# A change to a kernel

A Trainium2 kernel in raw Bass. Each change is traced through the code before it is run; then its result is given, and at the end why.

## The inputs

From the reference program:

~~~python
D_MODEL = 1024
BATCH = 1
SEQ = 256
DEPTH = 1
CHUNK = 64
CONV_A_GROUPS = 8
CONV_A_GROUP_DIM = D_MODEL // 16
CONV_A_DIM = CONV_A_GROUPS * CONV_A_GROUP_DIM
CONV_A_WIDTH = 3
DN_HEADS = 4
DN_HEAD_DIM = D_MODEL // 8
DN_DIM = DN_HEADS * DN_HEAD_DIM
DN_CONV_WIDTH = 4
MIX_DIM = CONV_A_DIM + DN_DIM
IN_PROJ_DIM = 3 * CONV_A_DIM + 4 * DN_DIM + 2 * DN_HEADS
N_GROUPS = 4
EXPERTS_PER_GROUP = 8
N_EXPERTS = N_GROUPS * EXPERTS_PER_GROUP
TOP_K = 2
EXPERT_FF = D_MODEL // 2
MOE_BLOCK = 128
EPS = 1e-6
DEPTH_2 = 2
N_EVEN = (DEPTH_2 + 1) // 2
N_ODD = DEPTH_2 // 2
RET_HEADS = 4
RET_DV = D_MODEL // 2 // RET_HEADS
RET_DK = RET_DV
ROPE_BASE = 10000.0
GLA_HEADS = 4
GLA_DV = D_MODEL // 2 // GLA_HEADS
GLA_DK = GLA_DV // 2
GLA_RANK = 16
GLA_TAU = 16.0
AB_IN = sum(AB_SIZES)
HGRN_DK = 128
HGRN_HEADS = D_MODEL // HGRN_DK
HGRN_DV = D_MODEL // HGRN_HEADS
C_IN = 4 * D_MODEL
D_FF = ((8 * D_MODEL // 3 + 255) // 256) * 256
N_EXPERTS_2 = 8
_drawn_inputs = setup_inputs
def setup_inputs(seed=0):
    out = dict(first_inputs(seed))
    for name, value in second_inputs(seed + 1).items():
        if name != "x":
            out[name + "_2"] = value
    return out
def setup_inputs(seed=0):
    import zlib
    import numpy as np
    out = dict(_drawn_inputs(seed))
    spreads = {}
    factors = {'norm_mix_g_2': 2.91,
     'norm_ffn_g_2': 9.13,
     'final_norm_g_2': 8.076,
     'gla_b_a2_2': 4.074,
     'ret_norm_g_2': 22.853,
     'gla_norm_g_2': 8.0,
     'hgrn_lb_logits_2': 8.0,
     'hgrn_norm_g_2': 30.417}
    for name, (base, spread) in spreads.items():
        noise = np.random.default_rng([zlib.crc32(name.encode()), seed]).standard_normal(out[name].shape)
        drawn = base * np.exp(spread * noise) if base else spread * noise
        out[name] = __import__('jax').numpy.asarray(drawn.astype(out[name].dtype))
    for name, factor in factors.items():
        out[name] = (out[name] * factor).astype(out[name].dtype)
    return out
~~~

## The kernel

This version passes the check below. Parts that the changes do not touch are left out, as marked.

~~~python
from contextlib import ExitStack
import concourse.bass as bass
from concourse import mybir
import numpy as np
F32 = mybir.dt.float32
F32R = mybir.dt.float32r
I32 = mybir.dt.int32
ALU = mybir.AluOpType
ACT = mybir.ActivationFunctionType
AX_X = mybir.AxisListType.X
EXP_LN = "natural_log_exp_and_others"
P = 128
T = 256
NT = T // P
D = 1024
KC = D // P
# ... lines 17 to 21 left out
HALF = PIECE // 2
# ... lines 23 to 25 left out
LOADS2 = ([("g", 0, k) for k in range(8)] + [("u", 0, k) for k in range(8)] + [("g", 1, k) for k in range(8)]
# ... lines 27 to 33 left out
C_EYE, C_GROUP, C_CAUSAL, C_BEFORE, C_IOTA, C_ROT = (n * P for n in range(6))
# ... lines 35 to 41 left out
ITEMS = ((0, 96), (5, 64), (1, 96), (2, 96), (6, 64), (3, 96), (7, 64), (4, 96))
# ... lines 43 to 61 left out
def constants():
# ... lines 63 to 74 left out
    for h in range(H4):
        rel = (f - p).astype(np.float32)
        c[:, C_RET + h * P:C_RET + (h + 1) * P] = np.where(same & (p <= f), np.exp(np.minimum(rel, P) * LOG_GAMMA[h]), 0)
        c[:, C_RETQ + h * CH:C_RETQ + (h + 1) * CH] = np.exp((np.arange(CH, dtype=np.float32) + 1) * LOG_GAMMA[h])
        c[:, C_RETK + h] = np.exp((CH - 1.0 - np.arange(P) % CH) * LOG_GAMMA[h])
    c[:, C_HALF] = np.arange(P) < CH
    c[:, C_HALF + 1] = np.arange(P) >= CH
    c[:, C_FREQ] = np.float32(10000.0) ** (-(np.arange(P) % 64 * 2).astype(np.float32) / 128)
    c[:, C_DESC:C_DESC + 32] = 32 - np.arange(32)
    c[:, C_KEY:C_KEY + 8] = np.where(np.arange(8) == 0, 1e5, -np.arange(8))
    c[:, C_RANK:C_RANK + 8] = [rank for rank, _ in ITEMS]
    for n in range(MOE2_PASSES):
        c[:, C_BASE + 8 * n:C_BASE + 8 * n + 8] = [n and slots + (n - 1) * 96 for _, slots in ITEMS]
# ... lines 88 to 96 stand in the diff
    def step(self):
        self.n += 1
        return self.sem, 1
    def name(self, what):
        assert (self.label, what) not in self.found, (self.label, what)
        self.found[self.label, what] = self.n
    def at(self, what):
        return self.sem, self.known[self.label, what] if self.known else 1
    def last(self, back=0):
        return self.sem, self.n - back
def program(nc, known, A):
    found = {}
    ctx = ExitStack()
    with ctx:
        def sb(name, shape, dt=F32):
            return ctx.enter_context(nc.sbuf_tensor(name, shape, dt))
        def sem(name):
            return ctx.enter_context(nc.semaphore(name))
        def steps(label):
            return Steps(sem(label), label, known, found)
        def two_views(name, shape, cuts):
            with ExitStack() as parts:
                rounded = [parts.enter_context(nc.sbuf_tensor(f"{name}_r{n}", [P, size], F32R))
# ... lines 120 to 137 left out
        before = consts[:, C_BEFORE:C_BEFORE + P]
# ... lines 139 to 142 left out
        def carve(at, n):
            assert at + n <= ARENA
            return arena[:, at:at + n]
        def carve_r(at, n):
            part = 0
            while at >= ARENA_CUTS[part]:
                at -= ARENA_CUTS[part]
                part += 1
            assert at + n <= ARENA_CUTS[part]
            return arena_r[part][:, at:at + n]
        def bank(b, n=1):
            return psum[:, b:b + n, :].rearrange("p b c -> p (b c)")
# ... lines 155 to 164 left out
        loaded_small = sem("loaded_small")
        loaded_consts = sem("loaded_consts")
        loaded_x = [sem(f"loaded_x_{r}") for r in range(4)]
        landed = {part: [sem(f"{part}_landed_{s}") for s in range(SLOTS)]
                  for part in ("one", "two")}
        gate_up_landed = [[sem(f"moe1_gate_up_landed_{s}_{half}") for half in range(2)] for s in range(4)]
        down_landed = [sem(f"moe1_down_landed_{x}") for x in range(2)]
        loaded_positions = sem("loaded_positions")
        out_written = sem("out_written")
        stages = ("mix1", "route1", "mix2", "ffn", "hgrn", "route2", "final")
        V = {s: steps(f"{s}_vector") for s in stages}
        S = {s: steps(f"{s}_scalar") for s in stages}
        E = {s: steps(f"{s}_tensor") for s in stages}
        G = {s: steps(f"{s}_pool") for s in stages}
        moe_sems = {}
        for m in ("moe1", "moe2"):
            moe_sems[m] = {w: sem(f"{m}_{w}") for w in (
# ... lines 182 to 188 stand in the diff
        def rows(w, r0, k):
            return w[r0:r0 + k * P, :].rearrange("(k p) n -> p k n", p=P), k, D
        w_in, w_out = A["w_in"][0], A["w_out"][0]
        ab_in, ab_out = A["ab_w_in_2"][0], A["ab_w_out_2"][0]
        c_in, c_out = A["c_w_in_2"][0], A["c_w_out_2"][0]
        ffn_g, ffn_u, ffn_d = A["ffn_w_gate_2"][0], A["ffn_w_up_2"][0], A["ffn_w_down_2"][0]
        FF = ffn_g.shape[1]
        FFC = FF // 256
        ONE = [("q", cols(w_in, 1536)), ("k", cols(w_in, 2048)), ("v", cols(w_in, 2560)),
               ("a_h", cols(w_in, 0)), ("a_c", cols(w_in, 1024)), ("a_b", cols(w_in, 512)),
               ("z", cols(w_in, 3072)), ("out1_0", cols(w_out, 0)), ("out1_1", cols(w_out, 512))]
        TWO = [("bqk", cols(ab_in, 2048)), ("bv", cols(ab_in, 2560)), ("aq", cols(ab_in, 0)),
# ... lines 201 to 212 left out
        def piece(part, name):
# ... lines 214 to 216 left out
            return (ring[:, slot, :], landed[part][slot],
                    sum(32 if x.startswith("ffn_gu") else 16 for x in before_))
# ... lines 219 to 228 left out
        C1, C2 = 32, 96
        PASSES1, PASSES2 = T // C1, -(-T // C2)
        wg1, wu1, wd1 = A["w_gate"][0], A["w_up"][0], A["w_down"][0]
        wg2, wu2, wd2 = A["moe_w_gate_2"][0], A["moe_w_up_2"][0], A["moe_w_down_2"][0]
        hi_at = 2400 + NT * D + 3584 + 768 + 560 + 1024
# ... lines 234 to 238 left out
        def moe2_landed(i, at):
            return landed2[at % SLOTS2], i * (16 * len(LOADS2) // SLOTS2) + 16 * (1 + at // SLOTS2)
# ... lines 241 to 245 left out
        def _(sp):
# ... lines 247 to 276 left out
            def send_down(w, x):
                sp.dma_start(ring[:, 4 + x, :].rearrange("p (k n) -> p k n", n=D),
# ... lines 279 to 311 left out
            def moe2_load(e, at):
                what, b, n = LOADS2[at]
                c0, Q = BLOCKS2[b]
                e = slice(e, e + 1) if isinstance(e, int) else bass.ds(e, 1)
                if what == "d":
                    quarter, half = n // 2, n % 2
                    size = Q // P * D // 2
# ... lines 319 to 331 left out
            def moe2_loads(i, e, first=0):
                for at in range(first, len(LOADS2)):
                    sp.wait_ge(moe2_used, i * len(LOADS2) + (at + 1 - SLOTS2))
# ... lines 335 to 358 left out
        def norm_scalar(act, st, waits):
# ... lines 360 to 362 left out
            nc.scalar.activation(RSTD, bank(7)[:, 0:T], ACT.Ln, bias=eps_col, scale=1.0 / D).then_inc(*s.step())
# ... lines 364 to 383 left out
        def normed(dve, st, after=lambda r: None):
# ... lines 385 to 393 left out
        def three(out, a, b, start, stop, **kw):
            (ah, al), (bh, bl) = a, b
            nc.tensor.matmul(out, ah, bh, start=start, stop=False, **kw)
            nc.tensor.matmul(out, ah, bl, start=False, stop=False, **kw)
            return nc.tensor.matmul(out, al, bh, start=False, stop=stop, **kw)
        tok = [ring_r[TOKENS][:, n * KC * T:(n + 1) * KC * T].rearrange("p (k t) -> p k t", t=T) for n in range(2)]
        w_hi = ring_r[HIS][:, :].rearrange("p (k n) -> p k n", n=512)
        def tokens_hi(act, st):
            for r in range(4):
                act.wait_ge(*V[st].at(f"h{r}"))
                nc.scalar.activation(quarter(tok[0], r), quarter(hT, r), ACT.Copy).then_inc(*S[st].step())
# ... lines 405 to 409 left out
        def tokens_lo(dve, st):
            for r in range(4):
                dve.wait_ge(*S[st].at(f"tok_hi{r}"))
                nc.vector.tensor_tensor(quarter(tok[1], r), quarter(hT, r), quarter(tok[0], r).bitcast(F32),
                                        ALU.subtract).then_inc(*V[st].step())
# ... lines 415 to 430 left out
        def weights_hi_of(act, st, part, name, quarters, before=None):
# ... lines 432 to 434 left out
            for q in quarters:
# ... lines 436 to 438 left out
                nc.scalar.activation(w_hi[:, :, c], w[:, :, c], ACT.Copy).then_inc(*S[st].step())
                S[st].name(f"{name}_hi{q}")
        def weights_lo_of(eng, steps_of, st, part, name, quarters=range(4)):
            w = ring[:, slot_of(part, name), :].rearrange("p (k n) -> p k n", n=512)
            lo = ring_r[slot_of(part, name)][:, :].rearrange("p (k n) -> p k n", n=512)
            for q in quarters:
                eng.wait_ge(*S[st].at(f"{name}_hi{q}"))
                c = slice(q * P, (q + 1) * P)
                eng.tensor_tensor(lo[:, :, c], w[:, :, c], w_hi[:, :, c].bitcast(F32), ALU.subtract)\
# ... lines 448 to 466 left out
        def project(pe, st, part, name, free, quarters=range(4)):
# ... lines 468 to 470 left out
            for q in quarters:
# ... lines 472 to 477 left out
                for k in range(KC):
                    mm = three(bank(b0 + half)[:, j * T:(j + 1) * T], (w_hi[:, k, c], lo[:, k, c]),
# ... lines 480 to 485 left out
        def project_rows(pe, st, part, name, free, quarters=range(4)):
# ... lines 487 to 489 left out
            for half in sorted({q // 2 for q in quarters}):
                pe.wait_ge(*G[st].at(f"{name}_lo{2 * half + 1}"))
                c = slice(half * 256, (half + 1) * 256)
                for t in range(NT):
# ... lines 494 to 497 left out
                    for k in range(KC):
                        mm = three(bank(b0 + t)[:, c], (tok[0][:, k, ts], tok[1][:, k, ts]),
# ... lines 500 to 762 left out
        def mixer1_scalar(act):
# ... lines 764 to 769 left out
            nc.scalar.activation(RSTD, bank(7)[:, 0:T], ACT.Ln, bias=eps_col, scale=1.0 / D).then_inc(*s.step())
# ... lines 771 to 784 left out
            def keep(name, out, func=ACT.Copy, rounded=0):
# ... lines 786 to 840 left out
            nc.scalar.activation(m1_X, bank(4, 2), ACT.Copy).then_inc(*s.step())
            s.name("X0")
            for n in range(1, len(LEVELS)):
                for half in range(2):
# ... lines 845 to 847 left out
                    nc.scalar.activation(m1_U[:, half * 512:(half + 1) * 512], bank(4 + half), ACT.Copy)\
# ... lines 849 to 851 left out
            nc.scalar.activation(m1_wT, bank(0, 2), ACT.Copy).then_inc(*s.step())
# ... lines 853 to 879 left out
        def mixer1_vector(dve):
# ... lines 881 to 937 left out
            nc.vector.tensor_tensor(gcol["kdec0"], gcol["gl"], gcol["gc"], ALU.subtract).then_inc(*v.step())
# ... lines 939 to 941 left out
            for h in range(H4):
                for t in range(NT):
                    nc.vector.tensor_scalar(inst(m1_DT, h, t), inst(bank(4, 2), h, t), ht(gcol["gc"])[:, h, t:t + 1],
                                            0.0, ALU.subtract, ALU.min).then_inc(*v.step())
# ... lines 946 to 1019 left out
            for n in range(1, len(LEVELS)):
                last = n == len(LEVELS) - 1
                for half in range(2):
                    dve.wait_ge(*e.at(f"Z{n}_{half}"))
                    c = slice(half * 512, (half + 1) * 512)
                    if not last:
                        nc.vector.tensor_tensor(m1_X[:, c], m1_X[:, c], bank(6 + half), ALU.subtract)\
                            .then_inc(*v.step())
                    nc.vector.tensor_tensor(m1_Y[:, c], m1_Y[:, c], bank(half), ALU.subtract).then_inc(*v.step())
# ... lines 1029 to 1033 left out
            for c in range(NCH):
                t, off = c // 2, (c % 2) * CH
                if c:
                    dve.wait_ge(*e.at(f"vp{c}"))
                    u = per_head(m1_u)[off:off + CH, :, t * P:(t + 1) * P]
                    nc.vector.tensor_tensor(u, u, bank(4)[off:off + CH, :].rearrange("p (h n) -> p h n", n=P),
                                            ALU.subtract).then_inc(*v.step())
# ... lines 1041 to 1073 left out
        r_hrow = carve(2400, NT * D)
        r_base = 2400 + NT * D
        o_Xg, o_silu, o_hid, o_hidT, o_y = (r_base, r_base + 1024, r_base + 1536, r_base + 2048, r_base + 2560)
        x_Xg, x_silu, x_hid, x_hidT, x_y = (carve(o_Xg, 1024), carve(o_silu, 512), carve(o_hid, 512),
                                            carve(o_hidT, 512), carve(o_y, 1024))
        r_base += 3584
        x_pick, x_share, x_shareT = (carve(r_base + 256 * n, 256) for n in range(3))
        r_base += 768
        r_base += 560
        r_work = carve(r_base, 1024)
        WARM = {"moe1": (34, 4), "moe2": (16, 4)}
        class Moe:
            def __init__(self, name, st, part, per, slots, experts, units, groups, gain, router, cell, tables):
                self.name, self.st, self.part, self.per, self.slots = name, st, part, per, slots
                self.experts, self.units, self.groups, self.gain, self.router = experts, units, groups, gain, router
                self.n_router = experts + groups
                self.iters, self.passes = experts // per, -(-T // slots)
                self.width = experts * self.passes + 2 * per
                self.cell = trips[0:1, cell:cell + 1]
                self.sem = moe_sems[name]
# ... lines 1094 to 1102 left out
        M1 = Moe("moe1", "route1", "moe1", 2, C1, NE1, 1, 4, param("ffn_g", 8), param("router1", 288), 0,
                 r_base + 1024)
        M2 = Moe("moe2", "route2", "moe2", 1, C2, NE2, 1, 0, param("ffn2_g", 8, 8), param("router2", 64), 1,
                 r_base - 560)
        def pick_first(dve, m, slots):
            dve.sem_inc(m.sem["pick_ready"], 1)
            C = m.slots
            for t in range(NT):
                for x in range(m.per):
                    at = (t * m.per + x) * C
                    ins = nc.vector.tensor_scalar(x_pick[:, at:at + C], consts[:, C_IOTA:C_IOTA + C],
                                                  slots[:, t, x:x + 1], None, ALU.is_equal)
            ins.then_inc(m.sem["pick_ready"], 1)
# ... lines 1116 to 1159 left out
        def route_scalar(act, m, waits):
# ... lines 1161 to 1166 left out
            nc.scalar.activation(rstd, bank(0)[:, 128:144], ACT.Ln, bias=eps_col, scale=1.0 / D).then_inc(*s.step())
# ... lines 1168 to 1171 left out
            for half in range(2):
                for t in range(NT):
                    act.wait_ge(*e.at(f"hrow{t}{half}"))
                    row = r_hrow[:, t * D:(t + 1) * D]
                    by_token_ = rstd[:, 8 * t:8 * t + 1]
                    if m.groups:
                        nc.scalar.activation(row.rearrange("p (k b c) -> p k b c", k=KC, b=KC)[:, :, 4 * half:4 * half + 4, :],
                                             bank(4 + 2 * t + half).rearrange("p (b c k) -> p k b c", b=4, k=KC),
                                             ACT.Copy, scale=by_token_).then_inc(*s.step())
                    else:
                        nc.scalar.activation(row[:, half * 512:half * 512 + 512], bank(4 + 2 * t + half),
                                             ACT.Copy, scale=by_token_).then_inc(*s.step())
# ... lines 1184 to 1192 left out
        def route_vector(dve, m):
# ... lines 1194 to 1199 left out
            def do(ins):
                ins.then_inc(*v.step())
# ... lines 1202 to 1219 left out
            if g:
# ... lines 1221 to 1223 left out
                nc.vector.tensor_tensor(gd, lg[:, :, 0:g], top.unsqueeze(2).to_broadcast([P, NT, g]), ALU.subtract)\
# ... lines 1225 to 1244 left out
            nc.vector.tensor_tensor(w[:, 520:522], top2, top, ALU.subtract).then_inc(*v.step())
# ... lines 1246 to 1272 left out
            if g:
                for t in range(NT):
                    do(nc.vector.scalar_tensor_tensor(m.by_pass(m.slot)[:, t], numbers.unsqueeze(2).to_broadcast([P, m.passes, n]),
                                                      -float(m.slots), g2[:, t, :].unsqueeze(1).to_broadcast([P, m.passes, n]),
# ... lines 1277 to 1279 left out
                do(nc.vector.scalar_tensor_tensor(over, numbers[:, 1:], float(m.slots),
                                                  w[:, 534:535].to_broadcast([P, m.passes - 1]), ALU.mult, ALU.is_lt))
            else:
# ... lines 1283 to 1301 left out
                for t in range(NT):
                    per_item(inner, g2[:, t, :])
                    do(nc.vector.tensor_tensor(m.by_pass(m.slot)[:, t], inner.unsqueeze(1).to_broadcast([P, m.passes, n]),
                                               base, ALU.subtract))
# ... lines 1306 to 1319 left out
        q_silu, q_hid, q_y, q_shareT = (a[0:PC, :] for a in (x_silu, x_hid, x_y, x_shareT))
        def pick_block(a, t, x, stride=PC):
            return a[:, t * stride + x * C1:t * stride + (x + 1) * C1]
        def moe_tensor(pe, m):
            sem_, per, C = m.sem, m.per, m.slots
            s, v = S[m.st], V[m.st]
            def gather(i):
                pe.wait_ge(sem_["pick_ready"], i + 2)
                pe.wait_ge(sem_["gathered_kept"], i + 1)
                for k in range(KC):
                    for t in range(NT):
                        mm = nc.tensor.matmul(bank(7)[:, k * PC:(k + 1) * PC],
                                              r_hrow[:, t * D + k * P:t * D + (k + 1) * P],
# ... lines 1333 to 1348 left out
            def share_transposed(i):
                pe.wait_ge(sem_["share_ready"], i + 2)
                pe.wait_ge(sem_["spread_added"], i * 4 + 1)
                for t in range(NT):
                    mm = nc.tensor.transpose(bank(4)[:, t * P:(t + 1) * P], x_share[:, t * P:(t + 1) * P], eye)
                mm.then_inc(sem_["shareT_done"], 1)
            def spread_back(i):
                pe.wait_ge(sem_["y_kept"], i + 1)
                pe.wait_ge(sem_["shareT_kept"], i + 2)
                for r in range(4):
# ... lines 1359 to 1364 left out
                    mm.then_inc(sem_["spread_done"], 1)
            def down(i):
# ... lines 1367 to 1371 left out
                w = [ring[:, 4 + x, :].rearrange("p (f n) -> p f n", n=D) for x in range(per)]
                for x in range(per):
                    pe.wait_ge(down_landed[x], 16 * (i + 1))
                pe.wait_ge(sem_["y_kept"], i + 1)
# ... lines 1376 to 1384 left out
            for w, first in (("up_done", 1), ("shareT_done", 2), ("spread_done", 5), ("gathered", 1),
                             ("hiddenT_done", 1), ("down_done", 1)):
                pe.sem_inc(sem_[w], first)
# ... lines 1388 to 1404 left out
        def moe_scalar(act, m):
            sem_ = m.sem
# ... lines 1407 to 1413 left out
            def keep_share(i):
                act.wait_ge(sem_["shareT_done"], i + 2)
                act.wait_ge(sem_["spread_done"], i * 4 + 1)
                nc.scalar.activation(q_shareT, bank(4)[0:PC, 0:T], ACT.Copy).then_inc(sem_["shareT_kept"], 1)
            def keep_gathered(i):
                act.wait_ge(sem_["gathered"], i + 2)
                nc.scalar.activation(q_Xg, bank(7), ACT.Copy).then_inc(sem_["gathered_kept"], 1)
            def keep_hidden(i):
                act.wait_ge(sem_["hiddenT_done"], i + 2)
                act.wait_ge(sem_["down_done"], i + 1)
                nc.scalar.activation(q_hidT.rearrange("p (f c) -> p f c", f=4),
                                     bank(6).rearrange("p (f c) -> p f c", f=4)[:, :, 0:PC], ACT.Copy)\
                    .then_inc(sem_["hiddenT_kept"], 1)
            def keep_y(i):
                act.wait_ge(sem_["down_done"], i + 2)
                act.wait_ge(sem_["spread_done"], i * 4 + 5)
                nc.scalar.activation(q_y[:, 0:512], bank(2)[0:PC, :], ACT.Copy)
                nc.scalar.activation(q_y[:, 512:1024], bank(2)[PC:2 * PC, :], ACT.Copy).then_inc(sem_["y_kept"], 1)
            def pair(i):
# ... lines 1433 to 1435 left out
                keep_y(i)
            for w, first in (("silu_done", 1), ("shareT_kept", 2), ("gathered_kept", 1), ("hiddenT_kept", 1),
                             ("y_kept", 1)):
                act.sem_inc(sem_[w], first)
# ... lines 1440 to 1448 left out
        def moe_vector(dve, m):
            sem_, per, C = m.sem, m.per, m.slots
            def pick(i):
                for t in range(NT):
                    for x in range(per):
                        at = i * per + (per + x)
                        col = slice(at, at + 1) if isinstance(at, int) else bass.ds(at, 1)
                        ins = nc.vector.tensor_scalar(pick_block(x_pick, t, x), consts[:, C_IOTA:C_IOTA + C],
                                                      m.slot[:, t, col], None, ALU.is_equal)
                ins.then_inc(sem_["pick_ready"], 1)
            def share(i):
                for t in range(NT):
                    for x in range(per):
                        col = bass.ds(i * per + x, 1)
                        ins = nc.vector.tensor_scalar(pick_block(x_share, t, x, P), consts[:, C_IOTA:C_IOTA + C],
                                                      m.slot[:, t, col], m.gate[:, t, col], ALU.is_equal, ALU.mult)
                ins.then_inc(sem_["share_ready"], 1)
# ... lines 1466 to 1472 left out
            def add_spread(i, after=lambda r: None):
                for r in range(4):
                    dve.wait_ge(sem_["spread_done"], i * 4 + r + 2)
# ... lines 1476 to 1479 left out
            for w, first in (("share_ready", 2), ("hidden_done", 1), ("spread_added", 5)):
                dve.sem_inc(sem_[w], first)
            nc.vector.memset(x_share, 0.0)
# ... lines 1483 to 1496 left out
            share(n)
            nc.vector.tensor_tensor(n_gain[:, 0:KC], param("final_g", 8), param("mix2_g", 8), ALU.mult)\
                .then_inc(*V["mix2"].step())
            weights = n_weights[:, 0:64].rearrange("p (k n) -> p k n", n=8)
            nc.vector.memset(weights[:, :, 0:4], 1.0).then_inc(*V["mix2"].step())
            nc.vector.tensor_tensor(weights[:, :, 4:8], param("final_g", 8).unsqueeze(2).to_broadcast([P, KC, 4]),
                                    param("final_g", 8).unsqueeze(2).to_broadcast([P, KC, 4]), ALU.mult)\
                .then_inc(*V["mix2"].step())
            V["mix2"].name("n_weights")
            dve.wait_ge(*V["mix2"].last())
            dve.wait_ge(sem_["spread_added"], n * 4 + 1)
            add_spread(n, lambda r: with_gain(dve, "mix2", n_gain, r, (sem_["spread_added"], n * 4 + r + 2)))
# ... lines 1509 to 1516 stand in the diff
            body(0)
            eng.wait_ge(*V[M2.st].at("trips"))
            n = M2.trip_count(eng)
            for i in range(1, LOOP_FROM):
                body(i)
            with nc.Fori(LOOP_FROM, n, engines=[eng.engine], hint_back_edge=True) as i:
                body(i)
            return n
        def column(i):
            return slice(i, i + 1) if isinstance(i, int) else bass.ds(i, 1)
        def by_row(ap, Q):
            return ap.rearrange("p (f c) -> p c f", c=Q // P)
        def by_chunk(ap, Q):
            return ap.rearrange("p (c f) -> p c f", c=Q // P)
        def moe2_tensor(pe):
            m = M2
            sem_ = m.sem
            e, s, v = E[m.st], S[m.st], V[m.st]
            def gather(i):
                C = slots_of(i)
                pe.wait_ge(sem_["pick_ready"], i + 2)
                for r in range(2):
                    for k in range(4 * r, 4 * r + 4):
                        for t in range(NT):
                            mm = nc.tensor.matmul(bank(3 + r)[:, (k % 4) * C2:(k % 4) * C2 + C],
                                                  r_hrow[:, t * D + k * P:t * D + (k + 1) * P],
                                                  x_pick[:, t * C2:t * C2 + C], start=(t == 0), stop=(t == NT - 1))
                    mm.then_inc(sem_["gathered"], 1)
            def gate_or_up(i, what, b, ks):
                Q = BLOCKS2[b][1]
                b0 = 0 if what == "g" else 3
                for k in ks:
                    at = LOADS2.index((what, b, k))
                    pe.wait_ge(*moe2_landed(i, at))
                    w = chunk(at)
                    for j in range(2):
                        for n in range(4):
                            h, a = n // 2, n % 2
                            x = k * C2 + a * MORE
                            mm = nc.tensor.matmul(bank(b0 + j)[n * MORE:(n + 1) * MORE, 0:Q], z_Xg[:, x:x + MORE],
                                                  w[:, (2 * h + j) * Q:(2 * h + j + 1) * Q],
                                                  start=(k == 0), stop=(k == KC - 1))
                    if is_large(i):
                        for q in range(4):
                            x = k * C2 + MAIN
                            mm = nc.tensor.matmul(bank(b0 + 2)[q * MORE:(q + 1) * MORE, 0:Q], z_Xg[:, x:x + MORE],
                                                  w[:, q * Q:(q + 1) * Q], start=(k == 0), stop=(k == KC - 1))
                    mm.then_inc(moe2_used, 1)
            def share_transposed(i):
                pe.wait_ge(sem_["share_ready"], i + 2)
                for t in range(NT):
# ... lines 1568 to 1584 stand in the diff
                Q = BLOCKS2[b][1]
                b0 = 3 if b == 0 else 0
                pe.wait_ge(sem_["hidden_done"], i * 2 + b + 2)
                for j in range(3 if is_large(i) else 2):
                    for c in range(Q // P):
                        mm = nc.tensor.transpose(bank(b0 + j)[:, c * P:(c + 1) * P],
                                                 z_hid[:, j * 512 + c * P:j * 512 + (c + 1) * P], eye)
                mm.then_inc(sem_["hiddenT_done"], 1)
            def down(i, b, quarters):
                Q = BLOCKS2[b][1]
                n_c = Q // P
                pe.wait_ge(sem_["hiddenT_kept"], i * 2 + b + 2)
                for q in quarters:
                    at = LOADS2.index(("d", b, 2 * q))
# ... lines 1599 to 1601 left out
                    for c in range(n_c):
                        first, last = b == 0 and q == 0 and c == 0, b == 1 and q == 3 and c == n_c - 1
                        def rows_of(half, n0, n):
                            flat = c * D + half * 512 + n0
                            size = n_c * D // 2
                            return chunk(at + flat // size)[:, flat % size:flat % size + n]
                        for tile in range(4):
                            half, a = tile // 2, tile % 2
                            x = (j * 4 + c) * P + h * MAIN + a * MORE
                            mm = nc.tensor.matmul(bank(6)[tile * MORE:(tile + 1) * MORE, :], z_hidT[:, x:x + MORE],
                                                  rows_of(half, 0, 512), start=first, stop=last)
                        if is_large(i):
                            for tile in range(4):
                                x = (8 + c) * P + q * MORE
                                mm = nc.tensor.matmul(bank(7)[tile * MORE:(tile + 1) * MORE, 0:256],
                                                      z_hidT[:, x:x + MORE],
                                                      rows_of(tile // 2, tile % 2 * 256, 256), start=first, stop=last)
                        if c == 1 and b == 0:
                            mm.then_inc(moe2_used, 1)
                    mm.then_inc(moe2_used, 1 if b == 0 else 2)
# ... lines 1622 to 1630 stand in the diff
                gate_or_up(i, "u", 0, range(8))
                pe.wait_ge(sem_["silu_done"], i * 2 + 2)
                gate_or_up(i, "g", 1, range(4))
                hidden_transposed(i, 0)
                gate_or_up(i, "g", 1, range(4, 8))
                down(i, 0, (0, 1))
                gate_or_up(i, "u", 1, range(8))
                down(i, 0, (2, 3))
                hidden_transposed(i, 1)
                gather(i + 1)
                down(i, 1, range(4))
            for w, first in (("shareT_done", 2), ("spread_done", 5), ("gathered", 1), ("hiddenT_done", 1)):
                pe.sem_inc(sem_[w], first)
# ... lines 1644 to 1652 left out
        def gate_up_used(i, what, b):
            return moe2_used, i * len(LOADS2) + LOADS2.index((what, b, KC - 1)) + 1
        def moe2_scalar(act):
            m = M2
            sem_ = m.sem
            v = V[m.st]
            def silu(i, b):
                Q = BLOCKS2[b][1]
                act.wait_ge(*gate_up_used(i, "g", b))
                act.wait_ge(sem_["hidden_done"], i * 2 + b + 1)
                for j in range(3 if is_large(i) else 2):
                    ins = nc.scalar.activation(by_chunk(z_silu[:, j * 512:j * 512 + Q], Q), by_row(bank(j)[:, 0:Q], Q),
                                               ACT.Silu)
                ins.then_inc(sem_["silu_done"], 1)
# ... lines 1667 to 1673 stand in the diff
                    act.wait_ge(sem_["gathered"], i * 2 + 2 + r)
                    kept, out = (ap.rearrange("p (k c) -> p k c", k=4)[:, :, 0:C] for ap in
                                 (z_Xg[:, r * 4 * C2:(r + 1) * 4 * C2], bank(3 + r)[:, 0:4 * C2]))
                    nc.scalar.activation(kept, out, ACT.Copy).then_inc(sem_["gathered_kept"], 1)
            def keep_hidden(i, b):
                Q = BLOCKS2[b][1]
                b0 = 3 if b == 0 else 0
                act.wait_ge(sem_["hiddenT_done"], i * 2 + b + 2)
                for j in range(3 if is_large(i) else 2):
                    ins = nc.scalar.activation(z_hidT[:, j * 512:j * 512 + Q], bank(b0 + j)[:, 0:Q], ACT.Copy)
                ins.then_inc(sem_["hiddenT_kept"], 1)
# ... lines 1685 to 1693 stand in the diff
                    keep_share(i)
                silu(i, 0)
                keep_hidden(i, 0)
                silu(i, 1)
                keep_hidden(i, 1)
                keep_gathered(i + 1)
                keep_y(i)
            for w, first in (("silu_done", 1), ("shareT_kept", 2), ("gathered_kept", 1), ("hiddenT_kept", 1),
                             ("y_kept", 1)):
                act.sem_inc(sem_[w], first)
            keep_gathered(0)
            n = moe2_items(act, item)
            keep_share(n)
            return n
        def moe2_vector(dve):
            m = M2
            sem_ = m.sem
            def pick(i):
                C = slots_of(i)
                for t in range(NT):
                    ins = nc.vector.tensor_scalar(x_pick[:, t * C2:t * C2 + C], consts[:, C_IOTA:C_IOTA + C],
                                                  m.slot[:, t, column(i + 1)], None, ALU.is_equal)
                ins.then_inc(sem_["pick_ready"], 1)
            def share(i):
                C = C2 if isinstance(i, int) and i == LOOP_FROM else slots_of(i - 1)
                dve.wait_ge(sem_["shareT_done"], i + 1)
                for t in range(NT):
                    ins = nc.vector.tensor_scalar(x_share[:, t * P:t * P + C], consts[:, C_IOTA:C_IOTA + C],
                                                  m.slot[:, t, column(i)], m.gate[:, t, column(i)],
                                                  ALU.is_equal, ALU.mult)
                ins.then_inc(sem_["share_ready"], 1)
            def hidden(i, b):
                Q = BLOCKS2[b][1]
                dve.wait_ge(sem_["silu_done"], i * 2 + b + 2)
                dve.wait_ge(*gate_up_used(i, "u", b))
                dve.wait_ge(sem_["hiddenT_done"], i * 2 + b + 1)
                for j in range(3 if is_large(i) else 2):
                    at = slice(j * 512, j * 512 + Q)
                    ins = nc.vector.tensor_tensor(by_chunk(z_hid[:, at], Q), by_chunk(z_silu[:, at], Q),
                                                  by_row(bank(3 + j)[:, 0:Q], Q), ALU.mult)
                ins.then_inc(sem_["hidden_done"], 1)
            def add_spread(i, after=lambda r: None):
                for r in range(4):
                    dve.wait_ge(sem_["spread_done"], i * 4 + r + 2)
                    x = xT[:, 2 * r:2 * r + 2, :]
# ... lines 1739 to 1769 stand in the diff
        c_qt, c_kt, c_AT = (carve(HC * n, HC) for n in (2, 3, 4))
        c_kd = [carve(HC * 5, HC), carve(HC * 6, HC)]
        c_S = [carve(HC * 7, 512), carve(HC * 7 + 512, 512)]
        y_cat = carve(HC * 8, KC * T)
        c_small = carve(HC * 20, 128)
        c_decay = c_small[:, 0:16]
        c_retk = c_small[:, 16:24]
        c_lb, c_omlb, c_kscale = c_small[:, 24:32], c_small[:, 32:40], c_small[:, 64:72]
        NL = len(LEVELS)
        c_early, c_late = (hT[:, 4 * n:4 * n + 4, :].rearrange("p k t -> p (k t)") for n in range(2))
        BANK_USES = ["r0", "r1", "r2", "kr"] + [f"r{n}" for n in range(3, NL + 1)]
        class Gated:
# ... lines 1782 to 1848 left out
        def gated_scalar_rows(act, x):
            s = S[x.st]
            for b in range(x.N // 512):
                act.wait_ge(*E[x.st].at(f"{x.tag}kr{b}"))
                for half in range(2):
                    nc.scalar.activation(c_kd[half][:, b * 512:(b + 1) * 512], bank(bank_of("kr") + b), ACT.Copy,
                                         scale=consts[:, C_HALF + half:C_HALF + half + 1]).then_inc(*s.step())
            s.name(x.tag + "kd")
        def gated_difference(dve, x, n):
# ... lines 1858 to 1862 left out
            nc.vector.tensor_tensor(older(w, size), edge, older(x.g, size), ALU.subtract).then_inc(*v.step())
            nc.vector.tensor_tensor(newer(w, size), newer(x.g, size), edge, ALU.subtract).then_inc(*v.step())
# ... lines 1865 to 1870 left out
        def gated_vector_round(dve, x, n):
# ... lines 1872 to 1877 left out
            if n == 0:
                chunks = x.g.rearrange("p (b i) -> p b i", i=CH)
                nc.vector.tensor_tensor(x.kl.rearrange("p (b i) -> p b i", i=CH),
                                        chunks[:, :, CH - 1:CH].to_broadcast([P, x.N // CH, CH]), chunks,
                                        ALU.subtract).then_inc(*v.step())
# ... lines 1883 to 2027 left out
        def keep_banks(act, st, name, names, base, out, func=ACT.Copy, scale=1.0, parts=range(2)):
            e, s = E[st], S[st]
            b0 = 2 * ((base + names.index(name)) % 2)
            for half in parts:
# ... lines 2032 to 2122 left out
        def mixer2_scalar(act, waits):
# ... lines 2124 to 2135 left out
            nc.scalar.activation(first.rearrange("p (t n) -> p t n", n=8)[:, :, 0:4], sums[:, :, 0:4], ACT.Ln,
                                 bias=eps_col, scale=1.0 / D).then_inc(*s.step())
# ... lines 2138 to 2147 left out
            nc.scalar.activation(second.rearrange("p (t n) -> p t n", n=8)[:, :, 0:4],
                                 second.rearrange("p (t n) -> p t n", n=8)[:, :, 0:4], ACT.Ln, bias=eps_col,
                                 scale=1.0 / D).then_inc(*s.step())
# ... lines 2151 to 2163 left out
            for half, (name, out, scale) in enumerate((("bqk_0", b_q, 64 ** -0.5), ("bqk_1", b_k, 1.0))):
                round_next(act, st, "two", PROJ2, "bqk", half)
                act.wait_ge(*e.at(name))
                nc.scalar.activation(out, bank(2 * (B2 % 2) + half), ACT.Copy, scale=scale).then_inc(*s.step())
                s.name(name)
                if half == 0:
                    act.wait_ge(*e.at("low"))
                    nc.scalar.activation(b_low[0:16, :], bank(6)[0:16, 0:T], ACT.Copy).then_inc(*s.step())
# ... lines 2172 to 2180 left out
            for name, out, kw in (("aq", a_q, {}), ("ak", a_k, {"scale": float(P) ** -0.5}), ("bg", b_gate, {})):
                for part in range(2):
                    gated_scalar_round(act, GLA, n)
                    keep(name, halves(out), parts=(part,), **kw)
# ... lines 2185 to 2195 left out
            for b in range(2):
                act.wait_ge(*e.at(f"akr{b}"))
                for half in range(2):
                    for h in (2 * b, 2 * b + 1):
                        nc.scalar.activation(c_kd[half][:, h * T:(h + 1) * T],
                                             bank(4 + b)[:, (h % 2) * T:(h % 2 + 1) * T], ACT.Copy,
# ... lines 2202 to 2210 left out
        def mixer2_vector(dve):
            st = "mix2"
            e, s, v = E[st], S[st], V[st]
            def do(ins):
                ins.then_inc(*v.step())
# ... lines 2216 to 2261 left out
            do(nc.vector.scalar_tensor_tensor(b_g, b_g, 0.0, c_qt[:, 0:512], ALU.min, ALU.subtract))
# ... lines 2263 to 2310 left out
        f_hid_hi = [carve_r(512 * n, 512) for n in range(2)]
        f_hid_lo = [carve_r(1024 + 512 * n, 512) for n in range(2)]
# ... lines 2313 to 2316 left out
        F_HI = 4
        def ffn_unit(n):
# ... lines 2319 to 2322 left out
            hi = carve_r(f_hi_at + (n % F_HI) * HALF, HALF)
            if what == "d":
                views = [x.rearrange("p (f n) -> p f n", n=D)
                         for x in (ring[:, slot, 0:HALF], ring_r[slot][:, 0:HALF], hi)]
            else:
# ... lines 2328 to 2330 left out
                views.append(hi.rearrange("p (k n) -> p k n", n=256))
            return (*views, (landed_sem, value), f"{name}_{1 if what == 'd' else a}")
        def ffn_tensor(pe):
# ... lines 2334 to 2337 left out
            def gate_first(n):
                _, lo, hi, _, name = ffn_unit(n)
# ... lines 2340 to 2343 left out
                first_product(pe, st, lambda j: bank(0)[:, j * T:(j + 1) * T], (hi, lo),
                              [slice(j * P, (j + 1) * P) for j in range(2)], done)
            def gate_or_up(n, a, c):
                if n == 0:
                    return gate_first(n)
                _, lo, hi, _, name = ffn_unit(n)
                for j in range(2):
                    for k in range(KC):
                        x = slice(j * P, (j + 1) * P)
                        mm = three(bank(2 * (c % 2) + a)[:, j * T:(j + 1) * T], (hi[:, k, x], lo[:, k, x]),
                                   (tok[0][:, k, :], tok[1][:, k, :]), k == 0, k == KC - 1)
                mm.then_inc(*e.step())
                e.name(name)
            def down(n, c):
                _, lo, hi, _, name = ffn_unit(n)
                pe.wait_ge(*v.at(f"hid_lo{c}"))
                for f in range(2):
                    y = slice(f * T, (f + 1) * T)
                    for d in range(KC):
                        x = slice(d * P, (d + 1) * P)
                        mm = three(bank(4 + d // 2)[:, (d % 2) * T:(d % 2 + 1) * T], (hi[:, f, x], lo[:, f, x]),
# ... lines 2365 to 2369 left out
            for n, (what, c) in enumerate(F_UNITS):
# ... lines 2371 to 2373 left out
                else:
                    if what == "g" and c >= 2:
                        pe.wait_ge(*v.at(f"hid{c - 2}"))
                    gate_or_up(n, "gu".index(what), c)
# ... lines 2378 to 2382 left out
        def ffn_scalar(act):
            st = "ffn"
            e, s, v = E[st], S[st], V[st]
            def split(n):
                src, _, hi, landed_at, _ = ffn_unit(n)
# ... lines 2388 to 2390 left out
                nc.scalar.activation(hi, src, ACT.Copy).then_inc(*s.step())
                s.name(f"w_hi{n}")
            def hidden_hi(c):
# ... lines 2394 to 2396 left out
                nc.scalar.activation(f_hid_hi[c % 2], f_hid[c % 2], ACT.Copy).then_inc(*s.step())
# ... lines 2398 to 2415 left out
        def ffn_weights_lo(dve, n):
            src, lo, hi, _, _ = ffn_unit(n)
            dve.wait_ge(*S["ffn"].at(f"w_hi{n}"))
            nc.vector.tensor_tensor(lo, src, hi.bitcast(F32), ALU.subtract).then_inc(*V["ffn"].step())
            V["ffn"].name(f"w_lo{n}")
        def ffn_vector(dve):
# ... lines 2422 to 2425 left out
            def hidden_lo(c):
# ... lines 2427 to 2429 left out
                nc.vector.tensor_tensor(f_hid_lo[c % 2], f_hid[c % 2], f_hid_hi[c % 2].bitcast(F32), ALU.subtract)\
# ... lines 2431 to 2496 left out
        def hgrn_scalar(act):
# ... lines 2498 to 2524 left out
            for part in range(2):
                keep(0, "f", halves(HG[0].k), func=ACT.Exp, scale=-1.0, parts=(part,))
# ... lines 2527 to 2532 left out
            for half, what, kw in ((0, "g", {}), (1, "f", {"func": ACT.Exp, "scale": -1.0}), (1, "q", {})):
                for part in range(2):
                    gated_scalar_round(act, HG[0], n)
                    keep(half, what, halves({"g": HG[0].gate, "f": HG[1].k, "q": HG[1].q}[what]), parts=(part,), **kw)
# ... lines 2537 to 2563 left out
        def hgrn_vector(dve):
            st = "hgrn"
            e, s, v = E[st], S[st], V[st]
            def do(ins):
                ins.then_inc(*v.step())
# ... lines 2569 to 2574 left out
            do(nc.vector.tensor_tensor(l0, lb[:, 0:8], m, ALU.subtract))
            do(nc.vector.tensor_tensor(l1, lb[:, 8:16], m, ALU.subtract))
# ... lines 2577 to 2585 left out
            do(nc.vector.tensor_tensor(c_lb, l1, l0, ALU.subtract))
# ... lines 2587 to 2677 left out
def laid_out(inputs):
# ... lines 2679 to 2688 left out
    parts = {
# ... lines 2690 to 2701 left out
    out["small"] = np.ascontiguousarray(np.concatenate([parts[n] for n, _ in _SMALL], axis=1))
# ... lines 2703 to 2711 left out
def kernel(**inputs):
# ... lines 2713 to 2721 left out
    return out.transpose(2, 1, 0).reshape(1, T, D)
~~~

## The check

Each version is built for the chip and then run in the instruction-level simulator with its race detector on. The run must end, and the outputs must be finite and agree with the reference within bounds. A version can fail by a data race, a semaphore race, a deadlock, NaN or inf, wrong values, a read of memory that it has not written, or a refusal by the build. The simulator fills memory that was never written with NaN and refuses most reads of bytes that still belong to an earlier tile. The race detector takes semaphore waits and drains, with what follows from them, as order. Queue order serves between TensorE's matmuls and transposes, except in the row-tile case below; on another engine it does not order a compute instruction's write after an earlier compute instruction's read, whatever the distance. It also counts as data races, when nothing orders them, two engines on one PSUM bank and 32-partition quadrant, reads included; two matmuls from different row tiles of one tiling mode into one bank and quadrant; and two Pool instructions in which different Q7 cores both read or both write the same 16 partitions, the cores being counted from each operand's start partition. A wait on an engine's compute instruction covers its earlier compute instructions. Most reads of SBUF or PSUM bytes last written under another tensor's name are refused, padding included.

## Change 1, to the kernel above

~~~diff
--- before.py
+++ after.py
@@ -88,9 +88,6 @@
     return c
 def is_large(i):
     return not isinstance(i, int) or not 0 <= i < LOOP_FROM or ITEMS[i][1] == 96
-SMALL_ITEMS = sum(slots == 64 for _, slots in ITEMS)
-def large_before(i):
-    return SMALL_ITEMS + sum(is_large(n) for n in range(i)) if isinstance(i, int) else i
 class Steps:
     def __init__(self, sem, label, known, found):
         self.sem, self.label, self.known, self.found, self.n = sem, label, known, found, 0
@@ -182,7 +179,7 @@
                 "gate_done", "up_done", "silu_done", "hidden_done", "hiddenT_done", "hiddenT_kept",
                 "down_done", "y_kept", "shareT_done", "shareT_kept", "spread_done", "spread_added",
                 "gathered", "gathered_kept", "pick_ready", "share_ready", "start")}
-        moe2_used, y_more_kept = sem("moe2_used"), sem("moe2_y_more_kept")
+        moe2_used, y_lo_kept, shareT_lo_kept = (sem(f"moe2_{w}") for w in ("used", "y_lo_kept", "shareT_lo_kept"))
         landed2 = [sem(f"moe2_landed_{s}") for s in range(SLOTS2)]
         def cols(w, c0, n=512):
             return w[:, c0:c0 + n].rearrange("(k p) n -> p k n", p=P), KC, n
@@ -1509,8 +1506,15 @@
         MAIN, MORE = 64, 32
         z_Xg = x_Xg[:, 0:KC * C2]
         z_silu, z_hid, z_hidT = (carve(hi_at + 2 * CHUNK + 1536 * n, 1536) for n in range(3))
+        y_hi, y_lo = carve_r(o_silu, D), carve_r(o_y, D)
+        share_hi, share_lo = carve_r(r_base - 560 - 256, T), carve_r(o_silu + D, T)
         def slots_of(i):
             return C2 if is_large(i) else MAIN
+        def y_parts(i, y):
+            parts = [(y[0:MAIN, h * 512:(h + 1) * 512], bank(6)[h * MAIN:(h + 1) * MAIN, :]) for h in range(2)]
+            if is_large(i):
+                parts += [(y[MAIN:C2, q * 256:(q + 1) * 256], bank(7)[q * MORE:(q + 1) * MORE, 0:256]) for q in range(4)]
+            return parts
         def has_previous(i):
             return not isinstance(i, int) or i > 0
         def moe2_items(eng, body):
@@ -1568,17 +1572,17 @@
                     mm = nc.tensor.transpose(bank(5)[:, t * P:(t + 1) * P], x_share[:, t * P:(t + 1) * P], eye)
                 mm.then_inc(sem_["shareT_done"], 1)
             def spread_back(i, following=lambda r: None):
-                pe.wait_ge(sem_["y_kept"], i + 1)
-                pe.wait_ge(y_more_kept, large_before(i) + 1)
-                pe.wait_ge(sem_["shareT_kept"], i + 2)
-                K = P if is_large(i - 1) else MAIN
+                pe.wait_ge(y_lo_kept, i + 1)
+                pe.wait_ge(shareT_lo_kept, i + 2)
+                K = slots_of(i - 1)
                 for r in range(4):
                     if r >= 2:
                         pe.wait_ge(sem_["spread_added"], i * 4 + r)
                     for j in range(2):
                         k = 2 * r + j
-                        mm = nc.tensor.matmul(bank(3 + r % 2)[:, j * T:(j + 1) * T], x_y[0:K, k * P:(k + 1) * P],
-                                              x_shareT[0:K, :], start=True, stop=True)
+                        mm = three(bank(3 + r % 2)[:, j * T:(j + 1) * T],
+                                   (y_hi[0:K, k * P:(k + 1) * P], y_lo[0:K, k * P:(k + 1) * P]),
+                                   (share_hi[0:K, :], share_lo[0:K, :]), True, True)
                     mm.then_inc(sem_["spread_done"], 1)
                     following(r)
             def hidden_transposed(i, b):
@@ -1622,9 +1626,11 @@
             def item(i):
                 pe.wait_ge(sem_["gathered_kept"], i * 2 + 3)
                 pe.wait_ge(sem_["silu_done"], i * 2 + 1)
-                gate_or_up(i, "g", 0, range(4))
+                gate_or_up(i, "g", 0, range(3))
                 if has_previous(i):
                     share_transposed(i)
+                gate_or_up(i, "g", 0, range(3, 4))
+                if has_previous(i):
                     spread_back(i)
                 gate_or_up(i, "g", 0, range(4, 8))
                 pe.wait_ge(sem_["spread_added"], i * 4 + 5)
@@ -1667,7 +1673,7 @@
             def keep_share(i):
                 act.wait_ge(sem_["shareT_done"], i + 2)
                 act.wait_ge(sem_["spread_done"], i * 4 + 1)
-                nc.scalar.activation(x_shareT, bank(5)[:, 0:T], ACT.Copy).then_inc(sem_["shareT_kept"], 1)
+                nc.scalar.activation(share_hi, bank(5)[:, 0:T], ACT.Copy).then_inc(sem_["shareT_kept"], 1)
             def keep_gathered(i):
                 C = slots_of(i)
                 for r in range(2):
@@ -1685,9 +1691,8 @@
             def keep_y(i):
                 act.wait_ge(moe2_used, (i + 1) * len(LOADS2))
                 act.wait_ge(sem_["spread_done"], i * 4 + 5)
-                for h in range(2):
-                    ins = nc.scalar.activation(x_y[0:MAIN, h * 512:(h + 1) * 512], bank(6)[h * MAIN:(h + 1) * MAIN, :],
-                                               ACT.Copy)
+                for kept, out in y_parts(i, y_hi):
+                    ins = nc.scalar.activation(kept, out, ACT.Copy)
                 ins.then_inc(sem_["y_kept"], 1)
             def item(i):
                 if has_previous(i):
@@ -1739,31 +1744,36 @@
                     nc.vector.tensor_tensor(x, x, bank(3 + r % 2).rearrange("p (b t) -> p b t", t=T), ALU.add)\
                         .then_inc(sem_["spread_added"], 1)
                     after(r)
-            def keep_y(i):
-                dve.wait_ge(moe2_used, (i + 1) * len(LOADS2))
+            def keep_y_lo(i):
+                dve.wait_ge(sem_["y_kept"], i + 2)
                 dve.wait_ge(sem_["spread_done"], i * 4 + 5)
-                for q in range(4):
-                    ins = nc.vector.tensor_copy(x_y[MAIN:C2, q * 256:(q + 1) * 256],
-                                                bank(7)[q * MORE:(q + 1) * MORE, 0:256])
-                ins.then_inc(y_more_kept, 1)
+                for (kept, out), (hi, _) in zip(y_parts(i, y_lo), y_parts(i, y_hi)):
+                    ins = nc.vector.tensor_tensor(kept, out, hi.bitcast(F32), ALU.subtract)
+                ins.then_inc(y_lo_kept, 1)
+            def keep_share_lo(i):
+                dve.wait_ge(sem_["shareT_kept"], i + 2)
+                dve.wait_ge(sem_["spread_done"], i * 4 + 1)
+                nc.vector.tensor_tensor(share_lo, bank(5)[:, 0:T], share_hi.bitcast(F32), ALU.subtract)\
+                    .then_inc(shareT_lo_kept, 1)
             def item(i):
                 dve.wait_ge(sem_["gathered"], i * 2 + 3)
                 pick(i + 1)
                 if has_previous(i):
+                    keep_share_lo(i)
                     add_spread(i)
                 for b in range(2):
                     hidden(i, b)
                 share(i + 1)
-                if is_large(i):
-                    keep_y(i)
+                keep_y_lo(i)
             for w, first in (("share_ready", 2), ("hidden_done", 1), ("spread_added", 5)):
                 dve.sem_inc(sem_[w], first)
-            dve.sem_inc(y_more_kept, SMALL_ITEMS + 1)
-            nc.vector.memset(x_share, 0.0)
-            nc.vector.memset(x_y, 0.0).then_inc(sem_["start"], 1)
+            dve.sem_inc(y_lo_kept, 1)
+            dve.sem_inc(shareT_lo_kept, 2)
+            nc.vector.memset(x_share, 0.0).then_inc(sem_["start"], 1)
             dve.wait_ge(sem_["start"], 1)
             n = moe2_items(dve, item)
             dve.wait_ge(sem_["spread_added"], n * 4 + 1)
+            keep_share_lo(n)
             add_spread(n, lambda r: with_gain(dve, "final", param("final2_g", 8), r,
                                               (sem_["spread_added"], n * 4 + r + 2)))
         c_w = [carve(0, HC), carve(HC, HC)]
~~~

### Trace

1. The hunks, in order.
   - Hunk 1 removes `SMALL_ITEMS` and `large_before`.
   - Hunk 2 replaces semaphore `y_more_kept` with `y_lo_kept` and `shareT_lo_kept`.
   - Hunk 3 adds F32R views `y_hi`, `y_lo`, `share_hi`, `share_lo`, and helper `y_parts` over banks 6 and 7.
   - Hunk 4 makes `spread_back` wait on the two new semaphores, sets K to 96 or 64, and uses `three` into banks 3 and 4.
   - Hunk 5 moves `share_transposed` (bank 5) between gate chunks 2 and 3.
   - Hunk 6 makes ACT `keep_share` write `share_hi`.
   - Hunk 7 makes ACT `keep_y` write all of `y_hi`.
   - Hunk 8 adds DVE `keep_y_lo` and `keep_share_lo`, changes the initial increments, and drops the memset of `x_y`.

2. Addresses. `r_base` starts at 2400+2048=4448, so `o_silu`=5472 and `o_y`=7008. After 3584, 768 and 560 are added it is 9360.
   - `y_hi` is 5472..6496 and `share_lo` is 6496..6752.
   - `y_lo` is 7008..8032 and `share_hi` is 9360-816=8544..8800.
   - Neighbours in use: `r_hrow` 2400..4448, `z_Xg` 4448..5216, `x_pick` 8032..8288, `x_share` 8288..8544, the M2 tables from 8800, `r_work` from 9360. The `z_` buffers start above `hi_at`=10384.
   
   Nothing overlaps. `carve_r` asserts that each range lies inside one `ARENA_CUTS` part. The cuts are left out, so that assertion stays unread.

3. Names. Is any byte read under a different tensor from its writer? ACT writes `y_hi` and `share_hi` through `carve_r`. DVE reads them with `hi.bitcast(F32)` and PE reads them as F32R, all on the same handle. `y_lo` and `share_lo` are written by `tensor_tensor` and read by PE on one handle. `x_share` stays F32 for memset, write and transpose. The names agree.

4. Rows read against rows written. Item 0 has 96 slots: `y_parts` gives rows 0..63 from bank 6 and 64..95 from bank 7. `spread_back(1)` has K=`slots_of(0)`=96, all written in both halves. Item 1 has 64 slots, so `spread_back(2)` reads K=64 and rows 64..95 are not touched. Dropping the `x_y` memset therefore exposes no unwritten row, because K=P is gone.

5. Loop entry: a symbolic `i` gives K=96, although `LOOP_FROM` is left out. The removed `large_before` needed every small item before the loop, so 7 or 8 fits. With 7, item 6 (64 slots) precedes the first trip. Rows 64..95 of `y_hi` and `y_lo` then hold item 5, finite. `share(7)` uses `C = C2`, so columns 64..95 are rewritten for item 6. Its rank is 7, the last of eight. If ranks run from the fullest expert down, it holds at most 512/8=64 tokens and those columns are zero. The old K=P took the same product, so its value is preserved. With 8, item 7 is large and the question vanishes.

6. Share semaphores. DVE adds 2 to `shareT_lo_kept`; ACT starts `shareT_kept` at 2; PE starts `shareT_done` at 2 and `spread_done` at 5.
   - i=1: `share(1)` raises `share_ready` to 3, PE transposes, and `shareT_done` becomes 3.
   - ACT passes 3 and 5, and `shareT_kept` becomes 3.
   - `keep_share_lo(1)` needs 3 and 5, and raises `shareT_lo_kept` to 3.
   - PE needs `i + 2`=3. Spreading takes `spread_done` to 9, which `keep_share(2)` and `keep_share_lo(2)` require.
   
   On the last trip, n, the same formula holds: DVE calls `keep_share_lo(n)` before `add_spread`, and ACT calls `keep_share(n)`. PE's tail calls are left out and outside the diff.

7. y semaphores. After item 0, `keep_y(0)` takes `y_kept` from 1 to 2. `keep_y_lo(0)` waits for 2 and takes `y_lo_kept` to 2. `spread_back(1)` waits for `i + 1`=2. Small items now increment too, so the count is one per item and needs no correction. `keep_y(1)` waits `spread_done` 9, which follows `y_lo_kept` and hence DVE's read of old `y_hi`. The write-after-read is ordered.

8. Can bank 5 be accessed by two engines? DVE reads it only after `shareT_kept`, so ACT has finished. PE next writes bank 5 no earlier than gate "u", after `pe.wait_ge(sem_["spread_added"], i * 4 + 5)`. That increment comes from DVE after `keep_share_lo(i)`, so it covers the read. Gate chunk 3 meanwhile writes only banks 0..2. No conflict remains there.

9. Banks 6 and 7. ACT reads, then DVE after `y_kept`. PE writes them again in `down(i+1, 0, ...)`, behind `spread_back(i+1)` and its wait on `y_lo_kept`. The removed waits on `y_kept` and `shareT_kept` follow transitively, since DVE waited on both before incrementing. The Trainium skill's PSUM page makes bank by quadrant the unit of conflict; these waits separate whole banks.

10. Banks 3 and 4. Does `three` upset accumulation? Each j runs start, middle, stop before the next j starts. Clearing the bank's bits at j=1 cannot hurt finished j=0, as the Trainium skill's PSUM page describes clearing bits and not data. Spread r=2 and r=3 wait for DVE's add of r=0 and r=1.

11. Deadlock? DVE in item i: `pick(i+1)`, `keep_share_lo(i)`, `add_spread(i)`, hidden twice, `share(i+1)`, `keep_y_lo(i)`. The last needs ACT `keep_y(i)`, which needs PE's final `down(i, 1)`. PE's `gather(i+1)` before that needs only the early pick. PE's `share_transposed(i+1)` needs `share(i+1)`, queued before `keep_y_lo(i)`. `spread_back(i+1)` then needs `keep_share_lo(i+1)`, which depends on ACT and the transpose alone. No cycle closes. Chunk order 0..7 is unchanged for the loads.

12. Operand legality. `keep_y_lo` subtracts SBUF `hi` (start 0 or 64) from PSUM (start 0, 32, 64 or 96). The Trainium skill's VectorE page restricts the start partitions of two SBUF inputs; here one input is PSUM, which is also within the limit of one PSUM input. The widths are 512, 256 and 256 columns within banks. All spread matmuls start at row 0, so no different row tiles arise.

13. Values: hi×hi + hi×lo + lo×hi drops only lo×lo, the scheme used elsewhere in this kernel. `x_share` columns 96..127 stay zero from the memset, whose `start` increment is waited on before the first share.

14. Weighing. No race, cycle or unwritten read was found. The riskiest new access is DVE's read of bank 5 ahead of gate "u", closed by the `spread_added` wait at `i * 4 + 5`. The residual doubt is the unseen `ARENA_CUTS` assertion. The forecast is that the version passes.

Verdict before the run: it passes the check (chance of passing: 83 in 100).

### Result

The version passed the check. It also gave the right result on a Trainium2 chip.

## Why change 1 passed

A near version read memory that it had not written, or went out of bounds:

~~~text
RuntimeError: Attempt to read data for sbuf tensor arena_r1 (id: 21) accessed memory that's potentially conflicting with
  - arena (line 109, 
~~~

From that version to this one:

~~~diff
--- before.py
+++ after.py
@@ -1507,6 +1507,5 @@
         z_Xg = x_Xg[:, 0:KC * C2]
         z_silu, z_hid, z_hidT = (carve(hi_at + 2 * CHUNK + 1536 * n, 1536) for n in range(3))
-        y_at = (o_silu, o_y)
-        y_hi, y_lo = (carve_r(at, D) for at in y_at)
+        y_hi, y_lo = carve_r(o_silu, D), carve_r(o_y, D)
         share_hi, share_lo = carve_r(r_base - 560 - 256, T), carve_r(o_silu + D, T)
         def slots_of(i):
@@ -1576,5 +1575,5 @@
                 pe.wait_ge(y_lo_kept, i + 1)
                 pe.wait_ge(shareT_lo_kept, i + 2)
-                K = P if is_large(i - 1) else MAIN
+                K = slots_of(i - 1)
                 for r in range(4):
                     if r >= 2:
@@ -1771,8 +1770,5 @@
             dve.sem_inc(y_lo_kept, 1)
             dve.sem_inc(shareT_lo_kept, 2)
-            nc.vector.memset(x_share, 0.0)
-            for at in y_at:
-                ins = nc.vector.memset(carve(at, D), 0.0)
-            ins.then_inc(sem_["start"], 1)
+            nc.vector.memset(x_share, 0.0).then_inc(sem_["start"], 1)
             dve.wait_ge(sem_["start"], 1)
             n = moe2_items(dve, item)
~~~

The easiest place to break is `spread_back`'s partition count. Item 0 has 96 slots, so `keep_y` and `keep_y_lo`, through the views that `y_parts` lists, write rows 0..95 of `y_hi` and `y_lo` under their `carve_r` names. `K = slots_of(i - 1)` makes `spread_back(1)` read exactly those 96 rows. After item 1, which has 64 slots, K is 64.

The near version had `K = P if is_large(i - 1) else MAIN`, so after item 0 it read rows 0..127. Rows 96..127 had last been written by `nc.vector.memset(carve(at, D), 0.0)`, under the name `arena`. Its message reports a read of `arena_r1` conflicting with `arena`. The message is cut off, but the lines that differ leave one such pair: a spread matmul's operand and that memset. The deciding rule is the check's: most reads of bytes last written under another tensor's name are refused.

Here the y memsets are gone and no read reaches past row 95. `x_share` keeps its memset, but it is written and transposed under `arena` throughout.

The new bank 5 read is also ordered: `keep_share_lo` waits on `shareT_kept`, and `add_spread` follows it on the Vector queue. PE's wait on `spread_added` at `i * 4 + 5` therefore stands before gate "u" rewrites bank 5.

The trace in hindsight. Step 4, with the names in step 3, decided it: the reads end where the `carve_r` writes end.

One false step: 11 says `keep_share_lo(i+1)` "depends on ACT and the transpose alone". It also waits on `spread_done` at 4i+5, and stands behind `keep_y_lo(i)` and `pick(i+2)`, which waits for `gathered` at 2i+5. `spread_back(i)` and `gather(i+1)` supply those counts earlier on PE, so no cycle arises.

Step 5 rested on the unseen `LOOP_FROM` and a guessed rank order. Step 2 left the `ARENA_CUTS` assertion open; the successful build settles that the ranges fit. The pass does not show which `LOOP_FROM` holds.

To carry over. When operands move to a rounded view of the same bytes, compare each matmul's partition range with the rows written under that view's name; a zero fill through the other view does not cover the rest.
